# Early half-width start of the first gated convolution channel, and a new split and order of the convolution taps across Scalar, Vector and GpSimd

A Trainium2 kernel in raw Bass, reviewed for correctness before it was run.

## The reference

~~~python
import jax, jax.numpy as jnp
from jax import lax
import numpy as np
D_MODEL = 1024
BATCH = 1
SEQ = 1024
DEPTH = 1
D_MIX = D_MODEL
D_CONV = D_MIX // 2
N_CONV_HEADS = 8
CONV_WIDTH = 31
D_POOL = D_MIX - D_CONV
POOL_WINDOWS = (2, 4, 8, 16)
N_POOL_GROUPS = len(POOL_WINDOWS)
POOL_GROUP_DIM = D_POOL // N_POOL_GROUPS
D_IN = 2 * D_CONV + D_POOL
D_FF = 2816
FFN_CONV_WIDTH = 3
EPS = 1e-6
kernel_name = "hybrid_conformer_pool_convffn_block"
def _rmsnorm(x, g):
    xf = x.astype(jnp.float32)
    y = xf * lax.rsqrt(jnp.mean(xf * xf, axis=-1, keepdims=True) + EPS)
    return (y * g.astype(jnp.float32)).astype(x.dtype)
def _layernorm(x, g, b):
    xf = x.astype(jnp.float32)
    mu = jnp.mean(xf, axis=-1, keepdims=True)
    xc = xf - mu
    var = jnp.mean(xc * xc, axis=-1, keepdims=True)
    y = xc * lax.rsqrt(var + EPS) * g.astype(jnp.float32) + b.astype(jnp.float32)
    return y.astype(x.dtype)
def _causal_dwconv(x, w, b):
    k, c = w.shape
    y = lax.conv_general_dilated(
        x, w[:, None, :].astype(x.dtype), window_strides=(1,),
        padding=((k - 1, 0),), dimension_numbers=("NWC", "WIO", "NWC"),
        feature_group_count=c)
    return y + b
def _conformer_conv_mixer(a_val, a_gate, conv_w, conv_b, ln_g, ln_b):
    h = a_val * jax.nn.sigmoid(a_gate)
    h = _causal_dwconv(h, conv_w, conv_b)
    h = _layernorm(h, ln_g, ln_b)
    return jax.nn.silu(h)
def _multiscale_pool_mixer(xb, pool_w, pool_scale):
    bsz, s, _ = xb.shape
    xg = xb.reshape(bsz, s, N_POOL_GROUPS, POOL_GROUP_DIM).astype(jnp.float32)
    cs = jnp.cumsum(xg, axis=1)
    pos = jnp.arange(1, s + 1, dtype=jnp.float32)
    outs = []
    for gi, w in enumerate(POOL_WINDOWS):
        c = cs[:, :, gi]
        lag = jnp.pad(c[:, : s - w], ((0, 0), (w, 0), (0, 0)))
        cnt = jnp.minimum(pos, float(w))[None, :, None]
        outs.append((c - lag) / cnt - xg[:, :, gi])
    d = jnp.stack(outs, axis=2).astype(xb.dtype)
    y = jnp.einsum("bsgc,gcd->bsgd", d, pool_w).reshape(bsz, s, D_POOL)
    return y * pool_scale
def setup_inputs(seed: int = 0) -> dict:
    key = jax.random.key(seed)
    ks = jax.random.split(key, 17)
    f32 = jnp.float32
    L = DEPTH
    def nrm(k, shape, scale):
        return jax.random.normal(k, shape, f32) * scale
    return {
        "x": jax.random.normal(ks[0], (BATCH, SEQ, D_MODEL), f32),
        "norm_mix_g": 1.0 + nrm(ks[1], (L, D_MODEL), 0.05),
        "w_in": nrm(ks[2], (L, D_MODEL, D_IN), D_MODEL ** -0.5),
        "conv_a_w": nrm(ks[3], (L, CONV_WIDTH, D_CONV), CONV_WIDTH ** -0.5),
        "conv_a_b": nrm(ks[4], (L, D_CONV), 0.02),
        "ln_a_g": 1.0 + nrm(ks[5], (L, D_CONV), 0.05),
        "ln_a_b": nrm(ks[6], (L, D_CONV), 0.02),
        "pool_w": nrm(ks[7], (L, N_POOL_GROUPS, POOL_GROUP_DIM, POOL_GROUP_DIM), POOL_GROUP_DIM ** -0.5),
        "pool_scale": 1.0 + nrm(ks[8], (L, D_POOL), 0.1),
        "w_out": nrm(ks[9], (L, D_MIX, D_MODEL), D_MIX ** -0.5),
        "norm_ffn_g": 1.0 + nrm(ks[10], (L, D_MODEL), 0.05),
        "w_up": nrm(ks[11], (L, D_MODEL, 2 * D_FF), D_MODEL ** -0.5),
        "conv_f_w": nrm(ks[12], (L, FFN_CONV_WIDTH, D_FF), FFN_CONV_WIDTH ** -0.5),
        "conv_f_b": nrm(ks[13], (L, D_FF), 0.02),
        "w_down": nrm(ks[14], (L, D_FF, D_MODEL), D_FF ** -0.5),
        "norm_final_g": 1.0 + nrm(ks[15], (D_MODEL,), 0.05),
    }
def reference(x, norm_mix_g, w_in, conv_a_w, conv_a_b, ln_a_g, ln_a_b, pool_w,
              pool_scale, w_out, norm_ffn_g, w_up, conv_f_w, conv_f_b, w_down,
              norm_final_g):
    for l in range(DEPTH):
        h = _rmsnorm(x, norm_mix_g[l])
        proj = h @ w_in[l]
        a_val, a_gate, b_in = jnp.split(proj, [D_CONV, 2 * D_CONV], axis=-1)
        ya = _conformer_conv_mixer(a_val, a_gate, conv_a_w[l], conv_a_b[l],
                                   ln_a_g[l], ln_a_b[l])
        yb = _multiscale_pool_mixer(b_in, pool_w[l], pool_scale[l])
        x = x + jnp.concatenate([ya, yb], axis=-1) @ w_out[l]
        h = _rmsnorm(x, norm_ffn_g[l])
        gate, val = jnp.split(h @ w_up[l], 2, axis=-1)
        gate = _causal_dwconv(gate, conv_f_w[l], conv_f_b[l])
        x = x + (jax.nn.silu(gate) * val) @ w_down[l]
    return _rmsnorm(x, norm_final_g)
_drawn_inputs = setup_inputs
def setup_inputs(seed=0):
    import zlib
    import numpy as np
    out = dict(_drawn_inputs(seed))
    spreads = {}
    factors = {'conv_a_b': 3.925, 'ln_a_b': 7.258, 'conv_f_b': 6.64}
    for name, (base, spread) in spreads.items():
        noise = np.random.default_rng([zlib.crc32(name.encode()), seed]).standard_normal(out[name].shape)
        drawn = base * np.exp(spread * noise) if base else spread * noise
        out[name] = __import__('jax').numpy.asarray(drawn.astype(out[name].dtype))
    for name, factor in factors.items():
        out[name] = (out[name] * factor).astype(out[name].dtype)
    return out
~~~

## The kernel before

This version passed the check below.

Parts that the change does not touch are left out, as marked.

~~~python
from contextlib import ExitStack
import concourse.bass as bass
from concourse import mybir
P = 128
BANK = 512
F32 = mybir.dt.float32
F32R = mybir.dt.float32r
ALU = mybir.AluOpType
ACT = mybir.ActivationFunctionType
def hybrid_block(nc, x, norm_mix_g, w_in, conv_a_w, conv_a_b, ln_a_g, ln_a_b, pool_w, pool_scale,
                 w_out, norm_ffn_g, w_up, conv_f_w, conv_f_b, w_down, norm_final_g, out):
    _, SEQ, D = x.shape
    DEPTH, TAPS, D_CONV = conv_a_w.shape
    GROUPS, GDIM = pool_w.shape[1:3]
    D_FF = w_down.shape[1]
    FTAPS = conv_f_w.shape[1]
    WINDOWS = (2, 4, 8, 16)
    EPS = 1e-6
    KT = D // P
    TT = SEQ // P
    HALF = SEQ // 2
    HT = TT // 2
    CT = D_CONV // P
    FT = D_FF // P
    CHUNKS = FT // 2
# ... lines 26 to 39 left out
    SLOT, J = {}, {}
# ... lines 41 to 52 left out
    J_CONST = J["const",]
    J_T1, J_OUT, J_T2 = ([J[kind, m] for m in range(TT)] for kind in ("t1", "out", "t2"))
    J_IN = [J["in", n] for n in range(2 * CT + GROUPS)]
    J_POOL = [J["pool", n] for n in range(GROUPS)]
    J_LN, J_BACK = ([[J[kind, h, b] for b in range(2)] for h in range(2)] for kind in ("ln", "back"))
    F_SLOT = 1
    UPS = 4
    J_FFN = jobs(UPS)[0]
    J_BODY = counter[0]
    BODY = UPS + TT
# ... lines 63 to 69 left out
    IN_COLS = (0, D_CONV, W2, D_CONV + W2, 2 * D_CONV + W2, 2 * D_CONV)
    OUT_ROWS = (0, 2, 6, 4)
    U_OUT = len(IN_COLS)
    U_FFN = U_OUT + len(OUT_ROWS)
    W_SLOT = (0, 1, 2, 0, 1, 2, 0, 1, 2, 3)
    FFN_SLOT = {"g": 0, "v": 1, "d": 2}
    POOL_UNITS = 2
# ... lines 77 to 86 left out
    with ExitStack() as ctx:
        def sb(name, shape, dt=F32):
            return ctx.enter_context(nc.sbuf_tensor(name, shape, dt))
        def sem(name):
            return ctx.enter_context(nc.semaphore(name))
        ROWS = TAPS + 4
        BIAS, LN_G, LN_B, SCALE = range(TAPS, ROWS)
# ... lines 94 to 101 left out
        RING = 4
# ... lines 103 to 109 left out
        IN, FFN, FINAL, LN = range(4)
# ... lines 111 to 116 left out
        with nc.sbuf_tensor("pw_hi", [P, GROUPS, P], F32R) as pw_hi:
            with nc.sbuf_tensor("pw_lo", [P, GROUPS, P], F32R) as pw_lo:
                pass
        gain = sb("gain", [P, D])
        with nc.sbuf_tensor("conv", [P, 2, CT, HALF], F32) as conv:
            with nc.sbuf_tensor("tokens", [P, GROUPS, SEQ], F32) as tokens:
                pass
            with nc.sbuf_tensor("w_hi3", [P, 2 * D], F32R) as w_hi3:
                with nc.sbuf_tensor("w_lo3", [P, 2 * D], F32R) as w_lo3:
# ... lines 126 to 134 left out
        slot = [ctx.enter_context(nc.psum_tensor(f"slot{s}", [P, 2 * BANK], F32)) for s in range(4)]
        def slot_of(n):
            return slot[SLOT[n]]
        consts_loaded = sem("consts_loaded")
# ... lines 139 to 145 left out
        pe_done = sem("pe_done")
        chan_ready = sem("chan_ready")
        hi_done = sem("hi_done")
        lo_done = sem("lo_done")
        lo_pool_done = sem("lo_pool_done")
        pw_done = sem("pw_done")
        squares_done = sem("squares_done")
        std_done = sem("std_done")
        rstd_done = sem("rstd_done")
        normed = sem("normed")
        act_hi_done = sem("act_hi_done")
        act_lo_done = sem("act_lo_done")
        sig_done = sem("sig_done")
        u_done = sem("u_done")
        first_tap_done = sem("first_tap_done")
        product_done = sem("product_done")
        light_step = sem("light_step")
        conv_step = sem("conv_step")
        conv_done = [sem(f"conv_done{h}") for h in range(2)]
        out_used = sem("out_used")
        tokens_ready = sem("tokens_ready")
        window_step = sem("window_step")
        d_step = sem("d_step")
        ln_step = sem("ln_step")
        ln_std_done = sem("ln_std_done")
# ... lines 171 to 176 left out
        gate_silu = sem("gate_silu")
        gated = sem("gated")
        gv_hi_done = sem("gv_hi_done")
        gv_lo_done = sem("gv_lo_done")
        x_added = sem("x_added")
        x2_done = sem("x2_done")
        out_ready = sem("out_ready")
        PIECES = ([("t1", m) for m in range(TT)] + [("ya", 0, j) for j in range(CT)] +
                  [("diff", n) for n in range(GROUPS)] + [("yb", n) for n in range(GROUPS)] +
                  [("t2", m) for m in range(HT - 2)] + [("ya", 1, j) for j in range(CT)] +
                  [("t2", m) for m in range(HT - 2, TT)])
        DONE = {piece: n + 1 for n, piece in enumerate(PIECES)}
        LIGHT = {(0, 1): 15, (1, 0): 14, (2, 0): 14, (3, 0): 6, (1, 1): 9, (2, 1): 15, (3, 1): 20}
        light_before, light_first = {}, {}
        for jh in LIGHT:
            light_first[jh] = len(light_first)
            light_before[jh] = sum(LIGHT[b] - 1 for b in light_before)
        WINDOW_STEPS = [sum(2 * (k + 1) for k in range(g, GROUPS)) for g in range(GROUPS)]
        LN_STEPS = 2 * HT + 2
        read = {J_CONST: (chan_ready, 2)}
        read |= {J_T1[m]: (act_lo_done, DONE["t1", m]) for m in range(TT)}
        for j in range(CT):
            read[J_IN[2 * j]] = (u_done, j + 1)
            read[J_IN[2 * j + 1]] = (sig_done, j + 1)
            read[J_IN[2 * CT + j]] = (tokens_ready, j + 1)
# ... lines 202 to 217 left out
        def _(sp):
# ... lines 219 to 250 left out
            sp.dma_start(raw_frows[FTAPS:FTAPS + 1, :], conv_f_b).then_inc(consts_loaded, 16)
            sp.dma_start(pw_raw, pool_w_v).then_inc(pool_w_loaded, 16)
            for q in range(2, U_FFN):
                load_unit(q)
            sp.wait_ge(pe_done, J_POOL[-1] + 1)
            load_gain(norm_ffn_g)
            sp.wait_ge(lo_done, LO0 - 2)
# ... lines 258 to 292 left out
        def _(pool):
# ... lines 294 to 300 left out
            def half_lo(q, t):
                s = W_SLOT[q]
                pool.wait_ge(hi_done, half_count(q, t))
                nc.gpsimd.tensor_tensor(half_of(w_lo[s][:, :], True, t), half_of(raw[:, q, :], True, t),
                                        half_of(w_hi[s][:, :].bitcast(F32), True, t),
                                        ALU.subtract).then_inc(lo_pool_done, 1)
            def windows(g, before):
                pool.wait_ge(tokens_ready, GROUPS - g)
                if g == GROUPS - 1:
                    pool.wait_ge(u_done, CT)
                else:
                    pool.wait_ge(d_step, 3 * (GROUPS - 1 - g))
                src = tokens[:, g, :]
                for b in range(g + 1):
# ... lines 315 to 320 left out
                    src = dst
            def light_taps(j, h, first=1, end=TAPS):
                pool.wait_ge(first_tap_done, light_first[j, h] + 1)
                for s in range(first, min(end, LIGHT[j, h])):
# ... lines 325 to 328 left out
                    dst = conv[:, h, j, (s if h == 0 else 0):HALF]
                    nc.gpsimd.tensor_tensor(dst, dst, prod[:, n % RING, (s if h == 0 else 0):HALF],
                                            ALU.add).then_inc(light_step, 1)
            for t in range(2):
                for q in range(POOL_UNITS):
                    half_lo(q, t)
            light_taps(0, 1)
            light_taps(1, 0)
            light_taps(2, 0)
            light_taps(3, 0)
            windows(3, 0)
            windows(2, WINDOW_STEPS[3])
            light_taps(1, 1, 1, 5)
            light_taps(1, 1, 5)
            windows(1, WINDOW_STEPS[2])
            windows(0, WINDOW_STEPS[1])
            light_taps(2, 1)
            light_taps(3, 1)
        @block.scalar
        def _(act):
            def norm_std(row, m):
                n = row * TT + m + 1
                act.wait_ge(squares_done, n - 1)
                squares = (z_sb if row == IN else tmp)[:, m % 2, :]
                nc.scalar.activation(squares, x_sb[:, m, :], ACT.Square,
                                     accum_out=sumsq[:, row, m:m + 1]).then_inc(squares_done, 1)
                act.wait_ge(squares_done, n)
                nc.scalar.activation(std[:, row, m:m + 1], sumsq[:, row, m:m + 1], ACT.Sqrt,
                                     bias=eps[:, 0:1], scale=1.0 / D).then_inc(std_done, 1)
            def transposed_hi(n, m):
                act.wait_ge(pe_done, n + 1)
                nc.scalar.activation(act_hi[:, :, m * P:(m + 1) * P],
                                     slot_of(n)[:, :].rearrange("p (k n) -> p k n", k=KT),
                                     ACT.Copy).then_inc(act_hi_done, 1)
            def half_hi(q, t):
                s, columns = W_SLOT[q], q < U_OUT
                nc.scalar.activation(half_of(w_hi[s][:, :], columns, t),
                                     half_of(raw[:, q % 2, :], columns, t), ACT.Copy).then_inc(hi_done, 1)
            def unit_hi(q, last_user=None):
                act.wait_ge(raw_loaded[q % 2], raw_loads(q, q % 2))
                if last_user is not None:
                    act.wait_ge(pe_done, last_user + 1)
                for t in range(2):
                    half_hi(q, t)
# ... lines 373 to 376 left out
                if m >= 1:
                    transposed_hi(J_T1[m - 1], m - 1)
                if 2 <= m < 6:
                    act.wait_ge(raw_loaded[m % 2], 16)
                    half_hi(m % 2, m // 2 - 1)
            transposed_hi(J_T1[TT - 1], TT - 1)
            act.wait_ge(pe_done, J_CONST + 1)
            consts = slot_of(J_CONST)
            nc.scalar.activation(chan[:, :, :], consts[:, 0:CT * ROWS]
                                 .rearrange("p (c r) -> p c r", c=CT), ACT.Copy).then_inc(chan_ready, 1)
            nc.scalar.activation(fchan[:, :, :], consts[:, BANK:BANK + FT * (FTAPS + 1)]
                                 .rearrange("p (c r) -> p c r", c=FT), ACT.Copy).then_inc(chan_ready, 1)
            act.wait_ge(pool_w_loaded, 16)
            act.wait_ge(normed, TT)
            nc.scalar.activation(pw_hi[:, :, :], pw_raw, ACT.Copy).then_inc(pw_done, 1)
            def gate_sigmoid(j):
                n = J_IN[2 * j + 1]
                act.wait_ge(pe_done, n + 1)
                if j >= 2:
                    act.wait_ge(u_done, j - 1)
                nc.scalar.activation(tmp[:, j % 2, :], slot_of(n)[:, :], ACT.Sigmoid).then_inc(sig_done, 1)
            def pool_tokens(g):
                n = J_IN[2 * CT + GROUPS - 1 - g]
                act.wait_ge(pe_done, n + 1)
                nc.scalar.activation(tokens[:, g, :], slot_of(n)[:, :], ACT.Copy).then_inc(tokens_ready, 1)
            def light_products(j, h, first=0, end=TAPS):
                if first == 0:
                    act.wait_ge(u_done, j + 1)
                    nc.scalar.activation(conv[:, h, j, :], u[:, j, h * HALF:(h + 1) * HALF], ACT.Identity,
                                         scale=chan[:, j, TAPS - 1:TAPS], bias=chan[:, j, BIAS:BIAS + 1])\
                      .then_inc(first_tap_done, 1)
                for s in range(max(first, 1), min(end, LIGHT[j, h])):
                    n = light_before[j, h] + s - 1
# ... lines 410 to 425 left out
            def ln_silu(h):
                for j in range(CT):
                    n = J_BACK[h][j // 2]
                    y = slot_of(n)[:, (j % 2) * BANK:(j % 2 + 1) * BANK]
                    act.wait_ge(pe_done, n + 1)
                    nc.scalar.activation(y, y, ACT.Silu, scale=chan[:, j, LN_G:LN_G + 1],
                                         bias=chan[:, j, LN_B:LN_B + 1]).then_inc(silu_done, 1)
# ... lines 433 to 436 left out
            gate_sigmoid(0)
            act.wait_ge(pw_done, 2)
            light_products(0, 1, 0, 9)
            unit_hi(3, J_IN[2])
            light_products(0, 1, 9)
            gate_sigmoid(1)
            unit_hi(4, J_IN[3])
            light_products(1, 0)
            gate_sigmoid(2)
            light_products(2, 0, 0, 8)
            unit_hi(5, J_IN[6])
            light_products(2, 0, 8)
            gate_sigmoid(3)
            light_products(3, 0)
            unit_hi(6, J_IN[7])
            pool_tokens(3)
            pool_tokens(2)
            unit_hi(7, J_IN[9])
            light_products(1, 1, 0, 5)
            pool_tokens(1)
            light_products(1, 1, 5)
            ln_z(0)
            ln_silu(0)
            pool_tokens(0)
            light_products(2, 1, 0, 5)
            def difference_hi(n):
                g = GROUPS - 1 - n
                act.wait_ge(d_step, 3 * (n + 1))
                nc.scalar.activation(act_hi[:, CT + g, :], tokens[:, g, :], ACT.Copy).then_inc(act_hi_done, 1)
            for n in range(GROUPS - 1):
                difference_hi(n)
            unit_hi(8, J_IN[2 * CT + 3])
            difference_hi(GROUPS - 1)
            def pool_output(n):
                g = GROUPS - 1 - n
                act.wait_ge(pe_done, J_POOL[n] + 1)
                nc.scalar.activation(act_hi[:, CT + g, :], slot_of(J_POOL[n])[:, :], ACT.Copy,
                                     scale=chan[:, g, SCALE:SCALE + 1]).then_inc(act_hi_done, 1)
            pool_output(0)
            pool_output(1)
            act.wait_ge(act_lo_done, DONE["diff", GROUPS - 1])
            unit_hi(9)
            light_products(2, 1, 5, 9)
            pool_output(2)
            light_products(2, 1, 9, 12)
            pool_output(3)
            light_products(2, 1, 12)
            light_products(3, 1, 0, 8)
            def ffn_hi(kind, i, t, q, par, last_user=None):
                act.wait_ge(raw_loaded[par], raw_loads(q, par))
                if last_user is not None:
                    act.wait_ge(pe_done, last_user + 1)
                nc.scalar.activation(half_of(w_hi[FFN_SLOT[kind]][:, :], kind != "d", t),
                                     half_of(raw[:, par, :], kind != "d", t), ACT.Copy).then_inc(hi_done, 1)
            def t2_std(m):
                act.wait_ge(x1_done, m + 1)
                if m >= 2:
                    act.wait_ge(pe_done, J_T2[m - 2] + 1)
                norm_std(FFN, m)
            t2_std(0)
            light_products(3, 1, 8, 11)
            t2_std(1)
            light_products(3, 1, 11, 15)
            transposed_hi(J_T2[0], 0)
            light_products(3, 1, 15)
            t2_std(2)
            transposed_hi(J_T2[1], 1)
            ln_z(1)
            t2_std(3)
            ln_silu(1)
            transposed_hi(J_T2[2], 2)
            for m in range(HT, TT):
                t2_std(m)
                transposed_hi(J_T2[m - 1], m - 1)
                if m == TT - 2:
                    act.wait_ge(out_used, 1)
                    ffn_hi("g", 0, 0, U_FFN, 0)
# ... lines 514 to 518 left out
            def body(i, par, first=False, last=False):
# ... lines 520 to 525 left out
                for t in range(2):
                    f = i * 2 + t
                    gate, value = up_job(i, 2 * t), up_job(i, 2 * t + 1)
                    c = fchan[:, f, :] if isinstance(i, int) else fchan[:, bass.ds(f, 1), :].squeeze(1)
                    act.wait_ge(pe_done, gate + 1)
                    if not first:
                        act.wait_ge(gv_lo_done, i * 2 + (t - 1))
# ... lines 533 to 537 left out
                    act.wait_ge(gate_taps, i * 2 + (t + 1))
                    nc.scalar.activation(tmp[:, t, :], tmp[:, t, :], ACT.Silu).then_inc(gate_silu, 1)
                    if not last:
                        ffn_hi("v", i + 1, t, vq, vpar, value)
                    act.wait_ge(gated, i * 2 + (t + 1))
                    nc.scalar.activation(gv_hi[:, par, t, :], tmp[:, t, :], ACT.Copy).then_inc(gv_hi_done, 1)
            body(0, 0, first=True)
            with act.Fori(1, CHUNKS - 2, 2) as i:
# ... lines 546 to 556 left out
        def _(dve):
            def norm_apply(row, m, gains):
                n = row * TT + m + 1
                dve.wait_ge(std_done, n)
                nc.vector.reciprocal(rstd[:, row, m:m + 1], std[:, row, m:m + 1]).then_inc(rstd_done, 1)
                dve.wait_ge(rstd_done, n)
                dve.wait_ge(gain_loaded, 16 * gains)
# ... lines 564 to 569 left out
                nc.vector.scalar_tensor_tensor(dst, x_sb[:, m, :], rstd[:, row, m:m + 1], gain[:, :],
                                               ALU.mult, ALU.mult).then_inc(done, 1)
            def transposed_lo(n, m, count):
                dve.wait_ge(act_hi_done, count)
                cols = slice(m * P, (m + 1) * P)
                nc.vector.tensor_tensor(act_lo[:, :, cols], slot_of(n)[:, :].rearrange("p (k n) -> p k n", k=KT),
                                        act_hi[:, :, cols].bitcast(F32), ALU.subtract).then_inc(act_lo_done, 1)
            def unit_lo(q):
                s, columns = W_SLOT[q], q < U_OUT
                for t in range(2):
                    dve.wait_ge(hi_done, 2 * q + t + 1)
                    nc.vector.tensor_tensor(half_of(w_lo[s][:, :], columns, t),
                                            half_of(raw[:, q % 2, :], columns, t),
                                            half_of(w_hi[s][:, :].bitcast(F32), columns, t),
                                            ALU.subtract).then_inc(lo_done, 1)
            for m in range(TT):
                norm_apply(IN, m, 1)
                if m >= 1:
                    transposed_lo(J_T1[m - 1], m - 1, DONE["t1", m - 1])
            transposed_lo(J_T1[TT - 1], TT - 1, DONE["t1", TT - 1])
            dve.wait_ge(pw_done, 1)
            nc.vector.tensor_tensor(pw_lo[:, :, :], pw_raw, pw_hi[:, :, :].bitcast(F32),
                                    ALU.subtract).then_inc(pw_done, 1)
            taps_made = {}
            conv_count = [0]
            last_step = {}
            def one_tap(j, h):
                s = taps_made.get((j, h), LIGHT.get((j, h), 0))
                taps_made[j, h] = s + 1
                tap = chan[:, j, TAPS - 1 - s:TAPS - s]
                a, e = max(h * HALF, s), (h + 1) * HALF
                dst = conv[:, h, j, a - h * HALF:HALF]
                if s == 0:
                    op = nc.vector.tensor_scalar(dst, u[:, j, a:e], tap, chan[:, j, BIAS:BIAS + 1],
                                                 ALU.mult, ALU.add)
# ... lines 605 to 609 left out
                    op = nc.vector.scalar_tensor_tensor(dst, u[:, j, a - s:e - s], tap, dst, ALU.mult, ALU.add)
                if s == TAPS - 1:
                    op.then_inc(conv_done[h], 1)
                else:
                    op.then_inc(conv_step, 1)
                    conv_count[0] += 1
                    last_step[j, h] = conv_count[0]
            def conv_taps(*runs):
                for n in range(max(r[2] for r in runs)):
                    for j, h, count in runs:
                        if n < count:
                            one_tap(j, h)
            def make_u(j):
                dve.wait_ge(sig_done, j + 1)
                nc.vector.tensor_tensor(u[:, j, :], slot_of(J_IN[2 * j])[:, :], tmp[:, j % 2, :],
                                        ALU.mult).then_inc(u_done, 1)
            def pool_difference(g):
                n = GROUPS - 1 - g
                w, sums = WINDOWS[g], tmp[:, g % 2, :]
                dve.wait_ge(window_step, WINDOW_STEPS[g])
                dve.wait_ge(small_ready, 1 + WINDOWS[-1])
                if n:
                    dve.wait_ge(d_step, 3 * n)
                nc.vector.tensor_tensor(edge[:, 0:w - 1], sums[:, 0:w - 1], inv_count[:, 0:w - 1],
                                        ALU.mult).then_inc(d_step, 1)
                nc.vector.scalar_tensor_tensor(tokens[:, g, w - 1:SEQ], sums[:, w - 1:SEQ], 1.0 / w,
                                               tokens[:, g, w - 1:SEQ], ALU.mult, ALU.subtract)\
                  .then_inc(d_step, 1)
                dve.wait_ge(d_step, 3 * n + 1)
                nc.vector.tensor_tensor(tokens[:, g, 0:w - 1], edge[:, 0:w - 1], tokens[:, g, 0:w - 1],
                                        ALU.subtract).then_inc(d_step, 1)
            def ln_stats(h):
                a, base = h * HT, LN_STEPS * h
                for i in range(HT):
                    n = J_LN[h][i // 2]
                    dve.wait_ge(pe_done, n + 1)
                    nc.vector.bn_stats(bn[:, a + i, :], slot_of(n)[:, (i % 2) * BANK:(i % 2 + 1) * BANK])\
                      .then_inc(ln_step, 1)
                for i in range(HT):
                    dve.wait_ge(ln_step, base + i + 1)
                    nc.vector.bn_aggr(mean_var[:, a + i, :], bn[:, a + i, :]).then_inc(ln_step, 1)
                dve.wait_ge(ln_std_done, h + 1)
                nc.vector.reciprocal(rstd[:, LN, a:a + HT], std[:, LN, a:a + HT]).then_inc(ln_step, 1)
                dve.wait_ge(ln_step, base + 2 * HT + 1)
                nc.vector.scalar_tensor_tensor(shift[:, a:a + HT], mean_var[:, a:a + HT, 0], -1.0,
                                               rstd[:, LN, a:a + HT], ALU.mult, ALU.mult).then_inc(ln_step, 1)
            def ya_lo(h):
                for j in range(CT):
# ... lines 658 to 663 left out
            def x1(m):
                dve.wait_ge(pe_done, J_OUT[m] + 1)
                if m >= HT:
                    dve.wait_ge(x_loaded[m], 32)
                nc.vector.tensor_tensor(x_sb[:, m, :], x_sb[:, m, :], slot_of(J_OUT[m])[:, :],
                                        ALU.add).then_inc(x1_done, 1)
            def t2_lo(m):
                transposed_lo(J_T2[m], m, DONE["t2", m])
            def difference_lo(n):
                g = GROUPS - 1 - n
                dve.wait_ge(act_hi_done, DONE["diff", n])
                nc.vector.tensor_tensor(act_lo[:, CT + g, :], tokens[:, g, :], act_hi[:, CT + g, :].bitcast(F32),
                                        ALU.subtract).then_inc(act_lo_done, 1)
            def yb_lo(n):
                g = GROUPS - 1 - n
                dve.wait_ge(act_hi_done, DONE["yb", n])
                nc.vector.scalar_tensor_tensor(act_lo[:, CT + g, :], slot_of(J_POOL[n])[:, :],
                                               chan[:, g, SCALE:SCALE + 1], act_hi[:, CT + g, :].bitcast(F32),
                                               ALU.mult, ALU.subtract).then_inc(act_lo_done, 1)
            unit_lo(2)
            dve.wait_ge(normed, TT)
            dve.wait_ge(chan_ready, 2)
            make_u(0)
            dve.wait_ge(u_done, 1)
            conv_taps((0, 0, 20))
            unit_lo(3)
            conv_taps((0, 0, 2))
            make_u(1)
            unit_lo(4)
            dve.wait_ge(u_done, 2)
            conv_taps((0, 0, 9), (0, 1, 14))
            make_u(2)
            dve.wait_ge(u_done, 3)
            conv_taps((1, 0, 17), (0, 1, 2))
            unit_lo(5)
            make_u(3)
            dve.wait_ge(u_done, 4)
            conv_taps((2, 0, 8))
            conv_taps((2, 0, 9), (3, 0, 9))
            pool_difference(3)
            conv_taps((3, 0, 16))
            unit_lo(6)
            ln_stats(0)
            pool_difference(2)
            unit_lo(7)
            conv_taps((1, 1, 3))
            pool_difference(1)
            ya_lo(0)
            conv_taps((1, 1, 2))
            for n in range(GROUPS - 1):
                difference_lo(n)
            pool_difference(0)
            unit_lo(8)
            difference_lo(GROUPS - 1)
            yb_lo(0)
            yb_lo(1)
            unit_lo(9)
            conv_taps((1, 1, 2))
            yb_lo(2)
            conv_taps((1, 1, 4))
            yb_lo(3)
            conv_taps((1, 1, 11))
            x1(0)
            conv_taps((2, 1, 3))
            norm_apply(FFN, 0, 2)
            x1(1)
            conv_taps((2, 1, 4))
            norm_apply(FFN, 1, 2)
            conv_taps((2, 1, 9))
            t2_lo(0)
            x1(2)
            conv_taps((3, 1, 3))
            norm_apply(FFN, 2, 2)
            t2_lo(1)
            conv_taps((3, 1, 8))
            ln_stats(1)
            x1(3)
            norm_apply(FFN, 3, 2)
            ya_lo(1)
            x1(4)
            t2_lo(2)
            norm_apply(FFN, 4, 2)
            t2_lo(3)
            def ffn_lo(kind, i, t, par):
                s = FFN_SLOT[kind]
                dve.wait_ge(hi_done, ffn_half(kind, i, t) + HI0)
                nc.vector.tensor_tensor(half_of(w_lo[s][:, :], kind != "d", t),
                                        half_of(raw[:, par, :], kind != "d", t),
                                        half_of(w_hi[s][:, :].bitcast(F32), kind != "d", t),
                                        ALU.subtract).then_inc(lo_done, 1)
            for m in range(HT + 1, TT):
                x1(m)
# ... lines 756 to 763 left out
            def gate(i, t):
# ... lines 765 to 768 left out
                for s in (1, 2):
                    if s == 2:
                        dve.wait_ge(gate_one, i * 2 + (t + 1))
                    nc.vector.scalar_tensor_tensor(tmp[:, t, s:SEQ], ps[:, 0:SEQ - s],
                                                   c[:, FTAPS - 1 - s:FTAPS - s], tmp[:, t, s:SEQ],
                                                   ALU.mult, ALU.add).then_inc(gate_one if s == 1 else gate_taps, 1)
            def gate_times_value(i, t):
                dve.wait_ge(gate_silu, i * 2 + (t + 1))
                dve.wait_ge(pe_done, up_job(i, 2 * t + 1) + 1)
                nc.vector.tensor_tensor(tmp[:, t, :], tmp[:, t, :], slot[(F_SLOT + 2 * t + 1) % 4][:, :],
                                        ALU.mult).then_inc(gated, 1)
            def gv_low(i, t, par):
                dve.wait_ge(gv_hi_done, i * 2 + (t + 1))
                nc.vector.tensor_tensor(gv_lo[:, par, t, :], tmp[:, t, :], gv_hi[:, par, t, :].bitcast(F32),
                                        ALU.subtract).then_inc(gv_lo_done, 1)
            def add_down(i, m):
                dve.wait_ge(pe_done, down_job(i, m) + 1)
                if isinstance(i, int) and i == 0:
                    dve.wait_ge(normed, 2 * TT)
# ... lines 788 to 790 left out
                nc.vector.tensor_tensor(x_sb[:, m, :], x_sb[:, m, :], slot[(F_SLOT + m) % 4][:, :],
                                        ALU.add).then_inc(x2_done if last else x_added, 1)
            def body(i, par, down=True, last=False):
                gpar, vpar = (par, 1 - par) if down else (0, 1)
# ... lines 795 to 833 left out
        def _(pe):
# ... lines 835 to 846 left out
            def constants():
# ... lines 848 to 853 left out
                R = FTAPS + 1
                for c in range(FT):
                    mm = nc.tensor.transpose(ps[:, BANK + c * R:BANK + (c + 1) * R],
                                             raw_frows[0:R, c * P:(c + 1) * P], ident[0:R, 0:R])
                mm.then_inc(pe_done, 1)
            def transpose_tile(n, m, count):
                slot_read(n)
                pe.wait_ge(normed, count)
                for k in range(KT):
                    mm = nc.tensor.transpose(slot_of(n)[:, k * P:(k + 1) * P], tmp[:, m % 2, k * P:(k + 1) * P],
                                             ident[:, :])
                mm.then_inc(pe_done, 1)
            pe.wait_ge(ident_ready, 2)
            for m in range(HT + 1):
                transpose_tile(J_T1[m], m, m + 1)
            def column_part(ps, s, t, h):
                w = [whole(b[s][:, :], True)[:, :, t * P:(t + 1) * P] for b in (w_hi, w_lo)]
                for k in range(KT):
# ... lines 872 to 874 left out
            def column_tile(ps, s, t):
                column_part(ps, s, t, 0)
                column_part(ps, s, t, 1).then_inc(pe_done, 1)
            order = [(2 * (j // 2) + b, j % 2) for j in range(CT) for b in range(2)] + [(4, 1), (4, 0), (5, 1), (5, 0)]
            def in_projection(n):
                q, t = order[n]
                slot_read(J_IN[n])
                pe.wait_ge(lo_done, 2 * (q - POOL_UNITS) + t + 1)
                column_tile(slot_of(J_IN[n]), W_SLOT[q], t)
            for n in range(2):
                slot_read(J_IN[n])
                pe.wait_ge(lo_pool_done, half_count(n, 0))
                pe.wait_ge(act_lo_done, DONE["t1", HT - 1])
                column_part(slot_of(J_IN[n]), W_SLOT[n], 0, 0)
                for m in ((5, 6), (7,))[n]:
                    transpose_tile(J_T1[m], m, m + 1)
            constants()
            pe.wait_ge(act_lo_done, DONE["t1", TT - 1])
            for n in range(2):
                column_part(slot_of(J_IN[n]), W_SLOT[n], 0, 1).then_inc(pe_done, 1)
            for n in range(2):
                pe.wait_ge(lo_pool_done, half_count(n, 1))
                slot_read(J_IN[2 + n])
                column_tile(slot_of(J_IN[2 + n]), W_SLOT[n], 1)
            def ln_to_tokens(h):
                pe.wait_ge(conv_done[h], CT)
                for b in range(2):
                    n = J_LN[h][b]
                    slot_read(n)
                    for i in range(2):
                        for j in range(CT):
                            cols = slice((2 * b + i) * P, (2 * b + i + 1) * P)
                            mm = nc.tensor.transpose(slot_of(n)[:, i * BANK + j * P:i * BANK + (j + 1) * P],
                                                     conv[:, h, j, cols], ident[:, :])
                    mm.then_inc(pe_done, 1)
            def ln_back(h):
                pe.wait_ge(z_done, HT * (h + 1))
                for b in range(2):
                    n = J_BACK[h][b]
                    slot_read(n)
                    for jj in range(2):
                        for i in range(HT):
                            at = (i % 2) * BANK + (2 * b + jj) * P
                            mm = nc.tensor.transpose(slot_of(n)[:, jj * BANK + i * P:jj * BANK + (i + 1) * P],
                                                     z_sb[:, i // 2, at:at + P], ident[:, :])
                    mm.then_inc(pe_done, 1)
            def out_units(m, rs, first=False, last=False):
                n = J_OUT[m]
# ... lines 923 to 925 left out
                for r in rs:
# ... lines 927 to 935 left out
                    if m == TT - 1 and r < 2:
                        mm.then_inc(out_used, 1)
                if last:
                    mm.then_inc(pe_done, 1)
            def out_projection(m):
                out_units(m, (0, 1, 2, 3), True, True)
# ... lines 942 to 950 left out
            ln_back(0)
            column_part(slot_of(J_IN[-1]), W_SLOT[q], t, 1).then_inc(pe_done, 1)
            def pool_product(n):
                g = GROUPS - 1 - n
                slot_read(J_POOL[n])
                pe.wait_ge(act_lo_done, DONE["diff", n])
                for h in range(2):
                    mm = three_passes(slot_of(J_POOL[n])[:, bank[h]], (pw_hi[:, g, :], pw_lo[:, g, :]),
                                      [a[:, CT + g, bank[h]] for a in act], True, True)
                mm.then_inc(pe_done, 1)
            out_units(0, (0, 1), first=True)
            pe.wait_ge(pw_done, 2)
            pool_product(0)
            pool_product(1)
# ... lines 965 to 989 left out
            def up(i, t, kind, first=False):
# ... lines 991 to 993 left out
                elif isinstance(i, int) and i == 1:
                    pe.wait_ge(gate_taps if kind == "g" else gated, t + 1)
                else:
                    pe.wait_ge(x_added, i * TT + (r + UPS - 2 * TT + 1))
                pe.wait_ge(lo_done, ffn_half(kind, i, t) + LO0)
                column_tile(slot[(F_SLOT + r) % 4], FFN_SLOT[kind], t)
            def down(i, par):
                last = isinstance(i, int) and i == CHUNKS - 1
                for m in range(TT):
                    if m < UPS:
                        if last:
                            pe.wait_ge(x_added, i * TT + (m - UPS + 1))
                        else:
                            pe.wait_ge(gated if m % 2 else gate_taps, i * 2 + (2 + m // 2 + 1))
                    else:
                        pe.wait_ge(x2_done if last else x_added, (0 if last else i * TT) + (m - UPS + 1))
                    if m == 0:
                        pe.wait_ge(lo_done, ffn_half("d", i, 1) + LO0)
# ... lines 1012 to 1044 left out
_INS = ["x", "norm_mix_g", "w_in", "conv_a_w", "conv_a_b", "ln_a_g", "ln_a_b", "pool_w", "pool_scale",
        "w_out", "norm_ffn_g", "w_up", "conv_f_w", "conv_f_b", "w_down", "norm_final_g"]
def kernel(**inputs):
# ... lines 1048 to 1053 left out
    for name in _INS:
        a = np.ascontiguousarray(inputs[name])
        arrays[f"in_{name}"] = a
        args.append(nc.dram_tensor(f"in_{name}", a.shape, mybir.dt.from_np(a.dtype), kind="ExternalInput").ap())
    out = nc.dram_tensor("out_0", inputs["x"].shape, F32, kind="ExternalOutput").ap()
# ... lines 1059 to 1062 left out
~~~

## The change

The change starts the depthwise convolution of channel tile 0 sooner. Once the first token half of the gate projection is in PSUM, ScalarE takes its sigmoid, VectorE forms that half of `u`, and tap work begins while TensorE still computes the second half. The `pw_lo` split and `unit_lo(2)` move behind the first taps. Tile (1, 1) goes wholly to VectorE, `LIGHT` is retuned, and the later products, taps, norms and transposed-tile splits are reordered to fill the gaps on all three engines.

~~~diff
--- before.py
+++ after.py
@@ -154,8 +154,11 @@
         rstd_done = sem("rstd_done")
         normed = sem("normed")
         act_hi_done = sem("act_hi_done")
         act_lo_done = sem("act_lo_done")
+        gate_half_done = sem("gate_half_done")
+        sig_half_done = sem("sig_half_done")
+        u_half_done = sem("u_half_done")
         sig_done = sem("sig_done")
         u_done = sem("u_done")
         first_tap_done = sem("first_tap_done")
         product_done = sem("product_done")
@@ -185,9 +188,9 @@
                   [("diff", n) for n in range(GROUPS)] + [("yb", n) for n in range(GROUPS)] +
                   [("t2", m) for m in range(HT - 2)] + [("ya", 1, j) for j in range(CT)] +
                   [("t2", m) for m in range(HT - 2, TT)])
         DONE = {piece: n + 1 for n, piece in enumerate(PIECES)}
-        LIGHT = {(0, 1): 15, (1, 0): 14, (2, 0): 14, (3, 0): 6, (1, 1): 9, (2, 1): 15, (3, 1): 20}
+        LIGHT = {(0, 1): 15, (1, 0): 14, (2, 0): 14, (3, 0): 6, (2, 1): 17, (3, 1): 20}
         light_before, light_first = {}, {}
         for jh in LIGHT:
             light_first[jh] = len(light_first)
             light_before[jh] = sum(LIGHT[b] - 1 for b in light_before)
@@ -337,13 +340,13 @@
             light_taps(2, 0)
             light_taps(3, 0)
             windows(3, 0)
             windows(2, WINDOW_STEPS[3])
-            light_taps(1, 1, 1, 5)
-            light_taps(1, 1, 5)
+            light_taps(2, 1, 1, 9)
             windows(1, WINDOW_STEPS[2])
+            light_taps(2, 1, 9, 12)
             windows(0, WINDOW_STEPS[1])
-            light_taps(2, 1)
+            light_taps(2, 1, 12)
             light_taps(3, 1)
         @block.scalar
         def _(act):
             def norm_std(row, m):
@@ -385,17 +388,22 @@
             nc.scalar.activation(chan[:, :, :], consts[:, 0:CT * ROWS]
                                  .rearrange("p (c r) -> p c r", c=CT), ACT.Copy).then_inc(chan_ready, 1)
             nc.scalar.activation(fchan[:, :, :], consts[:, BANK:BANK + FT * (FTAPS + 1)]
                                  .rearrange("p (c r) -> p c r", c=FT), ACT.Copy).then_inc(chan_ready, 1)
+            act.wait_ge(gate_half_done, 1)
+            act.wait_ge(pe_done, J_T1[6] + 1)
+            nc.scalar.activation(tmp[:, 0, 0:HALF], slot_of(J_IN[1])[:, 0:HALF], ACT.Sigmoid)\
+              .then_inc(sig_half_done, 1)
             act.wait_ge(pool_w_loaded, 16)
             act.wait_ge(normed, TT)
             nc.scalar.activation(pw_hi[:, :, :], pw_raw, ACT.Copy).then_inc(pw_done, 1)
             def gate_sigmoid(j):
                 n = J_IN[2 * j + 1]
                 act.wait_ge(pe_done, n + 1)
                 if j >= 2:
                     act.wait_ge(u_done, j - 1)
-                nc.scalar.activation(tmp[:, j % 2, :], slot_of(n)[:, :], ACT.Sigmoid).then_inc(sig_done, 1)
+                a = HALF if j == 0 else 0
+                nc.scalar.activation(tmp[:, j % 2, a:SEQ], slot_of(n)[:, a:SEQ], ACT.Sigmoid).then_inc(sig_done, 1)
             def pool_tokens(g):
                 n = J_IN[2 * CT + GROUPS - 1 - g]
                 act.wait_ge(pe_done, n + 1)
                 nc.scalar.activation(tokens[:, g, :], slot_of(n)[:, :], ACT.Copy).then_inc(tokens_ready, 1)
@@ -451,15 +459,16 @@
             unit_hi(6, J_IN[7])
             pool_tokens(3)
             pool_tokens(2)
             unit_hi(7, J_IN[9])
-            light_products(1, 1, 0, 5)
+            light_products(2, 1, 0, 5)
             pool_tokens(1)
-            light_products(1, 1, 5)
+            light_products(2, 1, 5, 9)
             ln_z(0)
+            light_products(2, 1, 9, 12)
             ln_silu(0)
             pool_tokens(0)
-            light_products(2, 1, 0, 5)
+            light_products(2, 1, 12, 15)
             def difference_hi(n):
                 g = GROUPS - 1 - n
                 act.wait_ge(d_step, 3 * (n + 1))
                 nc.scalar.activation(act_hi[:, CT + g, :], tokens[:, g, :], ACT.Copy).then_inc(act_hi_done, 1)
@@ -475,14 +484,13 @@
             pool_output(0)
             pool_output(1)
             act.wait_ge(act_lo_done, DONE["diff", GROUPS - 1])
             unit_hi(9)
-            light_products(2, 1, 5, 9)
+            light_products(2, 1, 15)
             pool_output(2)
-            light_products(2, 1, 9, 12)
+            light_products(3, 1, 0, 4)
             pool_output(3)
-            light_products(2, 1, 12)
-            light_products(3, 1, 0, 8)
+            light_products(3, 1, 4, 9)
             def ffn_hi(kind, i, t, q, par, last_user=None):
                 act.wait_ge(raw_loaded[par], raw_loads(q, par))
                 if last_user is not None:
                     act.wait_ge(pe_done, last_user + 1)
@@ -493,13 +501,13 @@
                 if m >= 2:
                     act.wait_ge(pe_done, J_T2[m - 2] + 1)
                 norm_std(FFN, m)
             t2_std(0)
-            light_products(3, 1, 8, 11)
+            light_products(3, 1, 9, 12)
             t2_std(1)
-            light_products(3, 1, 11, 15)
+            light_products(3, 1, 12, 16)
             transposed_hi(J_T2[0], 0)
-            light_products(3, 1, 15)
+            light_products(3, 1, 16)
             t2_std(2)
             transposed_hi(J_T2[1], 1)
             ln_z(1)
             t2_std(3)
@@ -586,11 +594,8 @@
                 norm_apply(IN, m, 1)
                 if m >= 1:
                     transposed_lo(J_T1[m - 1], m - 1, DONE["t1", m - 1])
             transposed_lo(J_T1[TT - 1], TT - 1, DONE["t1", TT - 1])
-            dve.wait_ge(pw_done, 1)
-            nc.vector.tensor_tensor(pw_lo[:, :, :], pw_raw, pw_hi[:, :, :].bitcast(F32),
-                                    ALU.subtract).then_inc(pw_done, 1)
             taps_made = {}
             conv_count = [0]
             last_step = {}
             def one_tap(j, h):
@@ -618,12 +623,13 @@
                 for n in range(max(r[2] for r in runs)):
                     for j, h, count in runs:
                         if n < count:
                             one_tap(j, h)
-            def make_u(j):
-                dve.wait_ge(sig_done, j + 1)
-                nc.vector.tensor_tensor(u[:, j, :], slot_of(J_IN[2 * j])[:, :], tmp[:, j % 2, :],
-                                        ALU.mult).then_inc(u_done, 1)
+            def make_u(j, half=None):
+                dve.wait_ge(sig_half_done if half == 0 else sig_done, j + 1)
+                a, e = (0, SEQ) if half is None else (half * HALF, (half + 1) * HALF)
+                nc.vector.tensor_tensor(u[:, j, a:e], slot_of(J_IN[2 * j])[:, a:e], tmp[:, j % 2, a:e],
+                                        ALU.mult).then_inc(u_half_done if half == 0 else u_done, 1)
             def pool_difference(g):
                 n = GROUPS - 1 - g
                 w, sums = WINDOWS[g], tmp[:, g % 2, :]
                 dve.wait_ge(window_step, WINDOW_STEPS[g])
@@ -679,24 +685,30 @@
                 dve.wait_ge(act_hi_done, DONE["yb", n])
                 nc.vector.scalar_tensor_tensor(act_lo[:, CT + g, :], slot_of(J_POOL[n])[:, :],
                                                chan[:, g, SCALE:SCALE + 1], act_hi[:, CT + g, :].bitcast(F32),
                                                ALU.mult, ALU.subtract).then_inc(act_lo_done, 1)
-            unit_lo(2)
             dve.wait_ge(normed, TT)
             dve.wait_ge(chan_ready, 2)
-            make_u(0)
-            dve.wait_ge(u_done, 1)
-            conv_taps((0, 0, 20))
+            make_u(0, 0)
+            dve.wait_ge(u_half_done, 1)
+            conv_taps((0, 0, 11))
+            dve.wait_ge(pw_done, 1)
+            nc.vector.tensor_tensor(pw_lo[:, :, :], pw_raw, pw_hi[:, :, :].bitcast(F32),
+                                    ALU.subtract).then_inc(pw_done, 1)
+            make_u(0, 1)
+            unit_lo(2)
+            conv_taps((0, 0, 14))
             unit_lo(3)
-            conv_taps((0, 0, 2))
+            conv_taps((0, 0, 6))
             make_u(1)
             unit_lo(4)
             dve.wait_ge(u_done, 2)
-            conv_taps((0, 0, 9), (0, 1, 14))
+            conv_taps((0, 1, 16), (1, 1, 8))
             make_u(2)
             dve.wait_ge(u_done, 3)
-            conv_taps((1, 0, 17), (0, 1, 2))
+            conv_taps((1, 0, 17), (1, 1, 5))
             unit_lo(5)
+            conv_taps((1, 1, 3))
             make_u(3)
             dve.wait_ge(u_done, 4)
             conv_taps((2, 0, 8))
             conv_taps((2, 0, 9), (3, 0, 9))
@@ -721,22 +733,22 @@
             conv_taps((1, 1, 2))
             yb_lo(2)
             conv_taps((1, 1, 4))
             yb_lo(3)
-            conv_taps((1, 1, 11))
+            conv_taps((1, 1, 4))
+            conv_taps((2, 1, 4))
             x1(0)
             conv_taps((2, 1, 3))
             norm_apply(FFN, 0, 2)
             x1(1)
             conv_taps((2, 1, 4))
             norm_apply(FFN, 1, 2)
-            conv_taps((2, 1, 9))
+            conv_taps((2, 1, 3))
             t2_lo(0)
+            conv_taps((3, 1, 11))
+            t2_lo(1)
             x1(2)
-            conv_taps((3, 1, 3))
             norm_apply(FFN, 2, 2)
-            t2_lo(1)
-            conv_taps((3, 1, 8))
             ln_stats(1)
             x1(3)
             norm_apply(FFN, 3, 2)
             ya_lo(1)
@@ -884,9 +896,11 @@
             for n in range(2):
                 slot_read(J_IN[n])
                 pe.wait_ge(lo_pool_done, half_count(n, 0))
                 pe.wait_ge(act_lo_done, DONE["t1", HT - 1])
-                column_part(slot_of(J_IN[n]), W_SLOT[n], 0, 0)
+                mm = column_part(slot_of(J_IN[n]), W_SLOT[n], 0, 0)
+                if n == 1:
+                    mm.then_inc(gate_half_done, 1)
                 for m in ((5, 6), (7,))[n]:
                     transpose_tile(J_T1[m], m, m + 1)
             constants()
             pe.wait_ge(act_lo_done, DONE["t1", TT - 1])
~~~

## The check

The check is the build for the chip, then a run in the instruction-level simulator with its race detector on. The run must end, and the outputs must be finite and agree with the reference within bounds. The ways it can end:

A. it passes
B. a data race: two accesses to the same memory (SBUF, PSUM or DRAM) that nothing orders, a PSUM bank conflict among them
C. a semaphore race: a wait that different increments can meet, or an increment or clear that is not ordered with a wait and can change what the wait sees
D. deadlock or hang: instructions wait on each other for ever, whether the build finds the cycle, the simulator stops, or the run times out
E. NaN or inf turns up in an output or on the way
F. wrong values: finite, but they differ from the reference by more than the check allows
G. a read of memory that was never written or still holds another tile's data, or an access out of bounds
H. the build refuses the kernel: no space, an operand or instruction that the hardware rules do not allow, or a check of the builder such as low-precision accumulation
I. the chip stops the program with an error

## The review, before the run

**Least trusted: the end of the mixer, Vector against Scalar.** VectorE's new order is `t2_lo(0)`, `conv_taps((3, 1, 11))`, `t2_lo(1)`, `x1(2)`, `norm_apply(FFN, 2, 2)`. Before, `x1(2)` came ahead of `t2_lo(1)`.

- `t2_lo(1)` calls `transposed_lo(J_T2[1], 1, DONE["t2", 1])`, which opens with `dve.wait_ge(act_hi_done, count)`. `PIECES` holds 8 t1, 4 ya, 4 diff and 4 yb before t2, so `DONE["t2", 0]` is 21 and `DONE["t2", 1]` is 22.
- Increment 22 comes from ScalarE's `transposed_hi(J_T2[1], 1)`.
- ScalarE's order is `transposed_hi(J_T2[0], 0)`, `light_products(3, 1, 16)`, `t2_std(2)`, `transposed_hi(J_T2[1], 1)`. `t2_std(2)` begins with `act.wait_ge(x1_done, m + 1)`, so it needs 3.
- `x1_done` is raised only by `x1(m)` on VectorE. At this point `x1(0)` and `x1(1)` have run, so it stands at 2. The third increment is `x1(2)`, directly behind `t2_lo(1)`.

VectorE therefore waits for 22 with `act_hi_done` at 21, while ScalarE waits for 3 with `x1_done` at 2. Each engine runs its stream in order, so neither wait can be met. The old order avoided this because `x1(2)` released `t2_std(2)` before VectorE asked for tile 1's high part. GpSimd and TensorE raise neither semaphore and cannot break the cycle.

**Does anything fail earlier?**

- Gate half: `gate_half_done` sits on the last matmul of `column_part(..., 0, 0)` for J_IN[1]. TensorE completes in order, so J_IN[0]'s first half is also done. Safe.
- `tmp[:, 0, 0:HALF]`: its last reader is the transpose of tile 6, covered by `act.wait_ge(pe_done, J_T1[6] + 1)`. Safe.
- PSUM: ScalarE and VectorE read bank 0 of two different slots while TensorE writes bank 1 of those slots. No shared bank.
- Slot reuse: `read` still uses `u_done` and `sig_done`, which now follow the second half. Both halves are issued in order, and VectorE also waits `u_half_done`. Safe.
- First 11 taps of (0, 0): they read only `u[:, 0, 0:HALF-s]`, which is inside the finished half. VectorE's taps of (0, 1) start after `u_done` reaches 2. Safe.
- `pw_hi`/`pw_lo` appear to share the space of `gain`. ScalarE still waits `normed` TT, and VectorE still waits `pw_done` 1. Safe.
- `pw_raw` is a view whose home is not shown. ScalarE's `pw_done` 2 wait before `light_products(0, 1, 0, 9)` points to `prod` or `conv[:, 1, 0]`. The early taps write only `conv[:, 0, 0]`. A small risk remains.
- VectorE tap counts: (0,0) 11+14+6 = 31; (0,1) 16 = 31−15; (1,1) 8+5+3+3+2+2+4+4 = 31; (2,1) 4+3+4+3 = 14 = 31−17; (3,1) 11 = 31−20. The rest are unchanged. Each half gets four `conv_done` increments.
- Product ring: `light_before` is 0, 14, 27, 40, 45, 61, with total 80. With four ring slots, products 12 to 14 of (2, 1) need GpSimd taps up to s = 10. Those follow `windows(1)`, which needs `d_step` 6 from `pool_difference(2)`. That depends on `ln_z(0)`, already issued on ScalarE. No cycle there.
- (3, 1) needs `light_step` 80. `light_products(3, 1, 16)` precedes `t2_std(2)`, so VectorE passes those taps and reaches the blocked wait.
- `first_tap_done` order matches `light_first` without (1, 1).
- Numerics: the tap arithmetic is the same; only which engine does some taps, and when, changes.

Chances: A 3%, B 3%, C 1%, D 90%, E 0.5%, F 1%, G 0.5%, H 0.5%, I 0.5%.

Forecast: D.

## The result

The version deadlocked.

~~~text
DeadlockException: Deadlock detected!
simulate(): machine quiescent with 24 timeline(s) still parked — deadlock:
  core 0 I-106: parked on SemWait { wait: SyncWait { sync_type: semaphore, id: 122, ant_name: Some("lo_done"), wait_mode: sem_ge_imm, wait_value: Some(19), wait_reg: None }, receive_overhead_ns: 0 }
  core 0 I-1798: parked on SemWait { wait: SyncWait { sync_type: semaphore, id: 129, ant_name: Some("act_hi_done"), wait_mode: sem_ge_imm, wait_value: Some(22), wait_reg: None }, receive_overhead_ns: 7 }
  core 0 I-1800: parked on DeviceAcquire { device: Engine { engine: DVE, component: WAIT_STAGE }, role: OTHER, parts: DeviceParts { mask: 65535, mode: 0 } }
  core 0 I-1802: parked on DeviceAcquire { device: Engine { engine: DVE, component: WAIT_STAGE }, role: OTHER, parts: DeviceParts { mask: 65535, mode: 0 } }
  core 0 I-1804: parked on DeviceAcquire { device: Engine { engine: DVE, component: WAIT_STAGE }, role: OTHER, parts: DeviceParts { mask: 65535, mode: 0 } }
  core 0 I-3503: parked on DeviceAcquire { device: Engine { engine: PE, component: WAIT_STAGE }, role: OTHER, parts: DeviceParts { mask: 65535, mode: 0 } }
  core 0 I-3503: parked on SemWait { wait: SyncWait { sync_type: semaphore, id: 150, ant_name: Some("x1_done"), wait_mode: sem_ge_imm, wait_value: Some(3), wait_reg: None }, receive_overhead_ns: 29 }
  core 0 I-3504: parked on DeviceAcquire { device: Engine { engine: PE, component: WAIT_STAGE }, role: OTHER, parts: DeviceParts { mask: 65535, mode: 0 } }
  core 0 I-3505: parked on DeviceAcquire { device: Engine { engine: PE, component: WAIT_STAGE }, role: OTHER, parts: DeviceParts { mask: 65535, mode: 0 } }
  core 0 I-3506: parked on DeviceAcquire { device: Engine { engine: PE, component: WAIT_STAGE }, role: OTHER, parts: DeviceParts { mask: 65535, mode: 0 } }
  core 0 I-3507: parked on DeviceAcquire { device: Engine { engine: PE, component: WAIT_STAGE }, role: OTHER, parts: DeviceParts { mask: 65535, mode: 0 } }
  core 0 I-3508: parked on DeviceAcquire { device: Engine { engine: PE, component: WAIT_STAGE }, role: OTHER, parts: DeviceParts { mask: 65535, mode: 0 } }
  core 0 I-3509: parked on DeviceAcquire { device: Engine { engine: PE, component: WAIT_STAGE }, role: OTHER, parts: DeviceParts { mask: 65535, mode: 0 } }
  core 0 I-3510: parked on DeviceAcquire { device: Engine { engine: PE, component: WAIT_STAGE }, role: OTHER, parts: DeviceParts { mask: 65535, mode: 0 } }
[cut]
~~~

## The repair

A later version passed the same check. Against the failing version:

~~~diff
--- before.py
+++ after.py
@@ -739,21 +739,21 @@
             x1(0)
             conv_taps((2, 1, 3))
             norm_apply(FFN, 0, 2)
             x1(1)
             conv_taps((2, 1, 4))
             norm_apply(FFN, 1, 2)
             conv_taps((2, 1, 3))
             t2_lo(0)
             conv_taps((3, 1, 11))
-            t2_lo(1)
             x1(2)
             norm_apply(FFN, 2, 2)
+            t2_lo(1)
             ln_stats(1)
             x1(3)
             norm_apply(FFN, 3, 2)
             ya_lo(1)
             x1(4)
             t2_lo(2)
             norm_apply(FFN, 4, 2)
             t2_lo(3)
             def ffn_lo(kind, i, t, par):
~~~

## Why

VectorE was told to read tile 1's transposed high part before it ran the `x1(2)` on which ScalarE's making of that part depends. The changed order on VectorE is `t2_lo(0)`, `conv_taps((3, 1, 11))`, `t2_lo(1)`, `x1(2)`, `norm_apply(FFN, 2, 2)`.

**VectorE's wait.** `t2_lo(1)` opens with `dve.wait_ge(act_hi_done, count)`, where count is `DONE["t2", 1]`. `PIECES` lists 8 t1, 4 ya, 4 diff and 4 yb pieces before t2, so tile 0 is piece 21 and tile 1 is piece 22. The tool's `act_hi_done` wait with `wait_value: Some(22)` is this wait. Among the printed lines no other wait on that semaphore uses 22.

**Who raises 22.** It is ScalarE's `transposed_hi(J_T2[1], 1)`. In ScalarE's order that comes after `transposed_hi(J_T2[0], 0)`, `light_products(3, 1, 16)` and `t2_std(2)`. `t2_std(2)` opens with `act.wait_ge(x1_done, m + 1)`, which asks for 3.

**Who raises `x1_done` to 3.** It is VectorE's `x1(2)`, which stands directly behind `t2_lo(1)`. Ahead of `t2_lo(1)` only `x1(0)` and `x1(1)` have run, so the count is 2.

VectorE therefore waits for ScalarE, which sits ahead of the holder of 22 at a wait that only a later VectorE instruction can meet. Each engine runs its stream in order, so the cycle is closed. The old order had `x1(2)` before `t2_lo(1)`, which released `t2_std(2)` in time.

**The other parked lines.** The parked `x1_done` entry with value 3 confirms that the third increment never came. Its number, I-3503, also stands on a PE line, so this entry may be TensorE's wait rather than ScalarE's. The list is cut, and ScalarE's entry may lie in the missing part. The `lo_done` wait for 19 is a consequence: `unit_lo` runs for units 2 to 9 with two increments each, which makes 16, and further increments come from `ffn_lo`, behind the blocked wait.

**The repair.** It removes `t2_lo(1)` from ahead of `x1(2)` and puts it after `norm_apply(FFN, 2, 2)`. Now `x1(2)` raises `x1_done` to 3, `t2_std(2)` runs, tile 1's high part is made, and `t2_lo(1)` finds its 22. No wait or increment is dropped, so this cures the cycle and does not merely silence the check. The essential part is that `t2_lo(1)` follows `x1(2)`. Placing it directly after `x1(2)`, before the norm, would also open the cycle in the printed code; that is not run.

Everything else in the change stays in the version that passed: the half-width gate, the late `pw_lo`, the new `LIGHT` and the other tap splits. None of it caused this deadlock.

**Not settled.** TensorE's stream around these jobs is left out. If its transpose for `J_T2[1]` sits behind a wait on `x1_done` 3, a second cycle ran through TensorE. It would have the same root and the same cure.

## On a chip

A chip would be expected to hang here too (not run), because the code leaves VectorE and ScalarE each at a semaphore wait that only the other's later instruction can meet. The Trainium skill's page "Debugging Trainium Hangs" gives unsatisfiable dependencies or semaphore waits as a cause of kernel hangs.

## The review in hindsight

The review named the cause and the right letter. The deciding step was to treat the moved `t2_lo(1)` as a wait with a number: it counted `PIECES` to get 22 and found the increment in `transposed_hi(J_T2[1], 1)`. It then read back along ScalarE to `t2_std(2)`, whose `act.wait_ge(x1_done, m + 1)` needs 3. The last link was that "The third increment is `x1(2)`, directly behind `t2_lo(1)`."

The values 22 and 3 both appear in the tool's list. The review also checked that `light_products(3, 1, 16)` stands ahead of `t2_std(2)`, so VectorE could pass its (3, 1) taps and reach the blocked wait. The gate half, the tap counts and the product ring, which it judged safe, are unchanged in the version that passed. The run gives no sign of a flaw in the argument.

## What to carry to other kernels

When calls are reordered on one engine of a hand-synchronised kernel, take each moved wait, count the value it needs, and find the instruction that raises it. Then read back along that engine's stream through every earlier wait, and check that none needs an increment which the first engine issues only after the moved call. Do this for small swaps at the end of a change as well as for its main idea: here the half-width start was sound, and moving one call past its neighbour closed the cycle.
